# A change to a kernel

A Trainium2 kernel in Tile for eight cores. Each change is traced through the code before it is run; then its result is given, and at the end why.

## The inputs

From the reference program:

~~~python
D_MODEL = 1024
BATCH = 1
SEQ = 2048
DEPTH = 1
CTX_LEN = 256
GRID_W = 64
MIX_WIDTH = D_MODEL
CONV_WIDTH = MIX_WIDTH // 2
RG_WIDTH = MIX_WIDTH - CONV_WIDTH
CONV_K = 31
CONV_PAD = (CONV_K - 1) // 2
RG_CONV_K = 4
RG_PAD_L = RG_CONV_K // 2
RG_PAD_R = RG_CONV_K - 1 - RG_PAD_L
RG_HEADS = 8
RG_HEAD_DIM = RG_WIDTH // RG_HEADS
RG_C = 8.0
FFN_DIM = ((11 * D_MODEL // 4 + 127) // 128) * 128
FFN_CONV_K = 3
N_MOD = 6
LN_EPS = 1e-5
DEEPNORM_ALPHA = (2.0 * DEPTH) ** 0.25
DEEPNORM_BETA = (8.0 * DEPTH) ** -0.25
COL_CONV_GATE = CONV_WIDTH
COL_RG_X = 2 * CONV_WIDTH
COL_RG_GATE = 2 * CONV_WIDTH + RG_WIDTH
IN_COLS = 2 * CONV_WIDTH + 2 * RG_WIDTH
kernel_name = "hybrid_conformer_rglru_dit_trunk"
~~~

The reference program's inputs, by name, type and shape, before any split over the cores:

~~~text
x: bfloat16 [1, 2048, 1024]
c: bfloat16 [1, 1024]
ctx: bfloat16 [1, 256, 1024]
c_ctx: bfloat16 [1024]
w_ada: bfloat16 [1, 1024, 6144]
b_ada: bfloat16 [1, 6144]
w_in: bfloat16 [1, 1024, 2048]
conv_w: bfloat16 [1, 31, 512]
conv_b: bfloat16 [1, 512]
conv_ln_g: bfloat16 [1, 512]
conv_ln_b: bfloat16 [1, 512]
rg_conv_w: bfloat16 [1, 4, 512]
rg_conv_b: bfloat16 [1, 512]
rg_wa: bfloat16 [1, 2, 8, 64, 64]
rg_ba: bfloat16 [1, 2, 512]
rg_wx: bfloat16 [1, 2, 8, 64, 64]
rg_bx: bfloat16 [1, 2, 512]
rg_lambda: bfloat16 [1, 2, 512]
w_out: bfloat16 [1, 1024, 1024]
ln1_g: bfloat16 [1, 1024]
ln1_b: bfloat16 [1, 1024]
ffn_up: bfloat16 [1, 1024, 5632]
ffn_dw: bfloat16 [1, 3, 3, 5632]
ffn_dw_b: bfloat16 [1, 5632]
ffn_down: bfloat16 [1, 2816, 1024]
ln2_g: bfloat16 [1, 1024]
ln2_b: bfloat16 [1, 1024]
~~~

## The kernel

This version passes the check below. Parts that the changes do not touch are left out, as marked.

~~~python
from concourse import bass, mybir
from concourse.libnrt import PhysicalAddress, get_dma_mask_from_physical, logical_to_physical_core_id
from concourse.masks import make_identity
BF = mybir.dt.bfloat16
F32 = mybir.dt.float32
A = mybir.ActivationFunctionType
O = mybir.AluOpType
E = mybir.EngineType
G = [list(range(8))]
ALPHA = 2.0 ** 0.25
EPS = 1e-5
DBG = None
def input_shard_spec():
    s8 = ("core_a", "core_b", "hbm")
    return {
        "x": (None, s8, None),
        "ctx": (None, s8, None),
        "conv_w": (None, None, s8),
        "conv_b": (None, s8),
        "rg_conv_w": (None, None, s8),
        "rg_conv_b": (None, s8),
        "rg_wa": (None, None, s8, None, None),
# ... lines 23 to 27 left out
def kernel(tc, ins, outs):
    nc = tc.nc
    with tc.manual_schedule(engines={E.PE, E.Activation, E.DVE, E.Pool}):
        body(tc, nc, ins, outs[0])
def body(tc, nc, ins, out):
    def dbg(name, ap):
        if DBG is None:
            return
        d = nc.dram_tensor(name, list(ap.shape), ap.dtype)
        nc.sync.dma_start(out=d[tuple(slice(None) for _ in ap.shape)], in_=ap)
        DBG.append(name)
    def xchg(dst, items):
        with tc.collective(replica_groups=G, shared_outs=[dst], sems=1) as cc:
            (r,) = cc.sems
            tot = 0
            for o, i, form, pat, sizes in items:
                tot += cc.remote_dma_broadcast_einops(o, i, remote_sem=r, sizes=sizes, **{form: pat})
            cc.wait_inc(r, tot, acquire=[dst])
    def a2a(dst, o, i):
        xchg(dst, [(o, i, "rearrange", "R p S c -> S p R c", None)])
    def gather(dst, o, i):
        xchg(dst, [(o, i, "repeat", "R p f -> S p R f", None)])
# ... lines 50 to 54 left out
    ):
        def bank(i, dt=F32, shape=None):
            return pp.tile(shape or [128, 512], dt, name=f"pb{i}", tag=f"pb{i}")
        def hold(ap):
            nc.vector.memset(ap, 0.0)
        ident = cp.tile([128, 128], BF, name="ident")
        make_identity(nc, ident[:])
        eps = cp.tile([128, 1], F32, name="eps")
        nc.vector.memset(eps[:], EPS)
        ones_bd = cp.tile([128, 128], BF, name="ones_bd")
# ... lines 65 to 67 left out
        id64 = cp.tile([128, 64], BF, name="id64")
        nc.vector.tensor_tensor(id64[:], ident[:, 0:64], ident[:, 64:128], O.add)
        id32 = cp.tile([128, 32], BF, name="id32")
        nc.vector.tensor_tensor(id32[:], id64[:, 0:32], id64[:, 32:64], O.add)
        WU = cp.tile([128, 8, 704], BF, name="WU")
        DW = cp.tile([128, 6, 9, 32], BF, name="DW")
        DWB = cp.tile([128, 4, 6], F32, name="DWB")
        P3c = cp.tile([128, 32], F32, name="P3c")
        A2 = cp.tile([128, 8, 4], F32, name="A2")
        A2f = A2[:].rearrange("p r b -> p (r b)")
        LT = cp.tile([128, 2, 1024], BF, name="LT")
        LTd = LT[:, :, 0:512]
        h2s = cp.tile([128, 2, 8, 128], BF, name="h2s")
        xr1 = cp.tile([128, 2, 1024], BF, name="xr1")
        A2b = cp.tile([128, 32], BF, name="A2b")
        junk = cp.tile([128, 1], F32, name="junk")
        def warm(func):
            nc.scalar.activation(junk[:], eps[:], func)
        def heat(n, bs):
            for i in range(n):
                mm(bank(bs[i % 2])[:], lhsT=ident[:], rhs=ident[:].unsqueeze(1).to_broadcast([128, 4, 128]), start=True, stop=True)
        with tc.sbuf_pool(name="mix", bufs=1) as mp:
            cin = mp.tile([128, 2, 8], BF, name="cin")
# ... lines 91 to 93 left out
            wadaA = mp.tile([128, 8, 256], BF, name="wadaA")
            nc.sync.dma_start(out=wadaA[:], in_=wada_src[:, :, bass.ds(pid * 256, 256)])
            PbA = mp.tile([2, 128], BF, name="PbA")
# ... lines 97 to 99 left out
            x_sb = mp.tile([128, 2, 1024], BF, name="x_sb", tag="x_sb")
# ... lines 101 to 105 left out
            ctx_sb = mp.tile([32, 1024], BF, name="ctx_sb")
            nc.scalar.dma_start(out=ctx_sb[:], in_=ins["ctx"][0])
            warm(A.Silu)
            win = [mp.tile([128, 8, 512], BF, name=f"win{i}", tag=f"win{i}") for i in range(4)]
            win_src = ins["w_in"][0].rearrange("(k p) n -> p k n", p=128)
            def load_win(i, n):
                c0 = 256 * n
                nc.sync.dma_start(
                    out=win[i][:, :, c0 : c0 + 256], in_=win_src[:, :, 512 * i + c0 : 512 * i + c0 + 256]
                )
            load_win(2, 0)
            P1 = mp.tile([40, 128], BF, name="P1")
# ... lines 118 to 125 left out
            XL = mp.tile([128, 2056], BF, name="XL")
            XC = mp.tile([128, 264], BF, name="XC")
# ... lines 128 to 131 left out
            U = mp.tile([128, 8, 158], BF, name="U")
            nc.gpsimd.memset(U[0:64, 0, 0:15], 0.0)
            nc.gpsimd.memset(U[64:128, 7, 143:158], 0.0)
            A1 = mp.tile([128, 8, 4], F32, name="A1")
            YC = mp.tile([128, 8, 128], BF, name="YC")
            YH = mp.tile([128, 8, 128], BF, name="YH")
# ... lines 138 to 142 left out
            def send(dsts, items):
                r, tot = next(sems), 0
                for o, i, form, pat, sizes in items:
                    tot += cc.remote_dma_broadcast_einops(o, i, remote_sem=r, sizes=sizes, **{form: pat})
                cc.wait_inc(r, tot, acquire=dsts)
            def send_a2a(dst, o, i):
                send([dst], [(o, i, "rearrange", "R p S c -> S p R c", None)])
            def send_gather(dst, i):
                send([dst], [(dst, i, "repeat", "R p f -> S p R f", None)])
            WA = mp.tile([128, 2, 128], BF, name="WA")
            nc.vector.memset(WA[:], 0.0)
            WAc = mp.tile([128, 2, 64], BF, name="WAc")
            wadaB = mp.tile([128, 8, 512], BF, name="wadaB", tag="wadaB")
            P3 = mp.tile([32, 128], BF, name="P3")
            P3a = mp.tile([4, 128], BF, name="P3a")
            P2 = mp.tile([9, 2, 352], BF, name="P2")
            PB = mp.tile([6, 128], BF, name="PB")
            nc.gpsimd.memset(PB[:], 0.0)
            def load_wadaB():
                nc.vector.tensor_copy(wadaB[:, 0, 0:512:256], rx[:, 7, 0:2])
                for n in range(2):
                    c0 = 256 * n
                    nc.sync.dma_start(
                        out=wadaB[:, :, c0 : c0 + 256], in_=wada_src[:, :, bass.ds(2048 + c0 + pid * 512, 256)]
                    )
                nc.sync.dma_start(
                    out=P3a[:],
                    in_=ins["b_ada"][:, bass.ds(2048 + pid * 512, 512)].rearrange("o (m n) -> (o m) n", m=4),
                )
            def load_params():
                hold(P3[0:8, 0:2])
                for i, nm in enumerate(["ln1_g", "ln1_b"]):
                    nc.sync.dma_start(out=P3[8 * i : 8 * i + 8, :], in_=ins[nm][0, :].rearrange("(k p) -> k p", p=128))
                for i, nm in enumerate(["conv_ln_g", "conv_ln_b"]):
                    nc.sync.dma_start(
                        out=P3[16 + 8 * i : 24 + 8 * i, :].rearrange("r (q c) -> r q c", q=2),
                        in_=ins[nm][0, :].rearrange("(r c) -> r c", c=64).unsqueeze(1).to_broadcast([8, 2, 64]),
                    )
                nc.sync.dma_start(
                    out=P2[:],
                    in_=ins["ffn_dw"][0].rearrange("a b (g c) -> (a b) g c", g=2)[:, :, bass.ds(pid * 352, 352)],
                )
                for g in range(2):
                    b_src = ins["ffn_dw_b"]
                    nc.sync.dma_start(
                        out=PB[3 * g : 3 * g + 2, :],
                        in_=b_src[0, bass.ds(2816 * g + pid * 352, 256)].rearrange("(i c) -> i c", c=128),
                    )
                    nc.sync.dma_start(
                        out=PB[3 * g + 2 : 3 * g + 3, 0:96], in_=b_src[:, bass.ds(2816 * g + 256 + pid * 352, 96)]
                    )
            wo_src = ins["w_out"][0].rearrange("(r p) d -> p r d", p=64)
            WO = {}
            def load_wo(i, t):
                WO[i] = mp.tile([128, 4, 1024], BF, name=f"WO{i}", tag=t)
                hold(WO[i][:, 0, 0:2])
                for q in range(2):
                    nc.sync.dma_start(out=WO[i][64 * q : 64 * q + 64], in_=wo_src[:, 4 * i : 4 * i + 4, :])
            up_src = ins["ffn_up"][0].rearrange("(k p) (g n) -> p k g n", p=128, g=2)
            def load_late():
                hold(WU[:, 0, 0:704:64])
                for g in range(2):
                    for c0, n, d0 in ((0, 256, 256 * g), (256, 64, 512 + 64 * g), (320, 32, 640 + 32 * g)):
                        nc.sync.dma_start(out=WU[:, :, d0 : d0 + n], in_=up_src[:, :, g, bass.ds(pid * 352 + c0, n)])
                hold(LT[:, :, 0])
                for i, nm in enumerate(["ln1_g", "ln1_b"]):
                    nc.sync.dma_start(out=LT[:, i, :], in_=ins[nm][:, :].to_broadcast([128, 1024]))
            cc16 = mp.tile([128, 2, 8], BF, name="cc16")
            nc.scalar.activation(cc16[:], cin[:], A.Silu)
            ptb = bank(3, BF, [128, 1024])
            nc.tensor.transpose(ptb[:, 0:2], PbA[:], ident[0:2, 0:2])
            bA = mp.tile([128, 2], F32, name="bA")
            nc.vector.tensor_copy(bA[:], ptb[:, 0:2])
            a1p = bank(4)
            for m in range(2):
                for j in range(8):
# ... lines 219 to 225 left out
            a1 = mp.tile([128, 4], F32, name="a1")
# ... lines 227 to 238 left out
            A1f = A1[:].rearrange("p r (b c) -> p (r b) c", b=2)
            warm(A.Softplus)
            xT = mp.tile([128, 8, 2, 128], BF, name="xT")
            ctxT = mp.tile([128, 8, 32], BF, name="ctxT")
            for q in range(2):
                tp = bank(q, BF, [128, 8, 128])
                for k in range(8):
                    nc.tensor.transpose(tp[:, k, :], x_sb[:, q, 128 * k : 128 * k + 128], ident[:])
                for h in range(2):
                    nc.vector.tensor_copy(xT[:, :, h, 64 * q : 64 * q + 64], tp[:, :, 64 * h : 64 * h + 64])
            tpc = bank(2, BF, [128, 8, 128])
            for k in range(8):
                nc.tensor.transpose(tpc[:, k, 0:32], ctx_sb[:, 128 * k : 128 * k + 128], ident[0:32, 0:32])
            nc.vector.tensor_copy(ctxT[:], tpc[:, :, 0:32])
            hT = mp.tile([128, 8, 2, 144], BF, name="hT")
# ... lines 254 to 260 left out
            ctm = mp.tile([128, 8, 32], BF, name="ctm")
            nc.gpsimd.tensor_tensor(ctm[:], ctxT[:], A1f[:, 8:16, 1:2].to_broadcast([128, 8, 32]), O.mult)
            for h in range(2):
# ... lines 264 to 268 left out
                )
            pt1 = bank(5, BF, [128, 1024])
            nc.tensor.transpose(pt1[:, 0:40], P1[:], ident[0:40, 0:40])
            P1c = mp.tile([128, 40], F32, name="P1c")
            nc.vector.tensor_copy(P1c[:], pt1[:, 0:40])
            CW = mp.tile([128, 2, 64], BF, name="CW")
            for p in range(2):
                for o in range(2):
                    sl = slice(64 * o, 64 * o + 64)
                    c = 31 + 2 * p + o
                    nc.vector.tensor_scalar(CW[sl, p, :], id64[sl, :], P1c[sl, c : c + 1], None, O.mult)
            sp = mp.tile([128, 4], F32, name="sp")
            nc.scalar.activation(sp[:, 0:1], P1c[:, 39:40], A.Softplus, scale=-1.0)
            warm(A.Tanh)
            nc.vector.tensor_scalar(sp[:, 1:2], sp[:, 0:1], -4.0, None, O.mult)
            nc.vector.tensor_scalar(sp[:, 2:3], sp[:, 0:1], 4.0, None, O.mult)
            hb2 = mp.tile([128, 2], F32, name="hb2")
            nc.vector.tensor_scalar(hb2[:], P1c[:, 37:39], 0.5, None, O.mult)
            for d in range(2):
                sl = slice(64 * d, 64 * d + 64)
                nc.vector.tensor_copy(WA[sl, :, sl], WAc[sl])
            ax = mp.tile([128, 2, 1024], BF, name="ax")
            nc.vector.tensor_scalar(ax[:], x_sb[:], ALPHA, None, O.mult)
            CD = mp.tile([128, 31, 64], BF, name="CD")
            P1h = mp.tile([128, 31], F32, name="P1h")
            nc.vector.tensor_scalar(P1h[:], P1c[:, 0:31], 0.5, None, O.mult)
            nc.gpsimd.tensor_tensor(
                CD[:],
                id64[:].unsqueeze(1).to_broadcast([128, 31, 64]),
                P1h[:].unsqueeze(2).to_broadcast([128, 31, 64]),
                O.mult,
            )
            for n in range(5):
                mm(bank(6 + n % 2)[:], lhsT=ident[:], rhs=x_sb[:, 0, 0:512], start=True, stop=True)
            rx = mp.tile([128, 8, 144], BF, name="rx")
            for g, (s0, n) in enumerate(((0, 3), (3, 3), (6, 2))):
                ps = bank(g)
                pv = ps[:, 0:432].rearrange("p (s c) -> p s c", s=3)
                for s in range(n):
                    w0 = 64 * (s0 + s)
                    for k in range(8):
                        for h in range(2):
                            mm(
                                pv[64 * h : 64 * h + 64, s, :],
                                lhsT=win[2][:, k, w0 : w0 + 64],
                                rhs=hT[:, k, h, :],
                                start=k == 0,
                                stop=k == 7,
                            )
                nc.scalar.copy(rx[:, s0 : s0 + n, :], pv[:, 0:n, :])
            pat = "R (h p) S c -> S p R h c"
            send(
                [XL[:], XC[:]],
                [
                    (
                        t[64 * o : 64 * o + 64, 2 - o : n + 2 - o].rearrange("p (R h c) -> p R h c", R=8, h=2),
                        rx[:, :, c0 : c0 + cn],
                        "rearrange",
                        pat,
                        {"h": 2},
                    )
                    for o in range(2)
                    for t, n, c0, cn in ((XC, 256, 128, 16), (XL, 2048, 0, 128))
                ],
            )
            load_wadaB()
            hold(win[3][:, 0, 0:512:256])
            load_win(3, 0)
            load_wo(2, "win2")
            load_win(3, 1)
            us = mp.tile([128, 8, 128], BF, name="us")
            tg = mp.tile([128, 8, 128], BF, name="tg")
            def proj_h(w, half, b, mid=None):
                ps = bank(b).rearrange("p (s c) -> p s c", s=4)
                for s in range(4):
                    if s == 2 and mid is not None:
                        mid()
                    w0 = 64 * (4 * half + s)
                    for k in range(8):
                        for h in range(2):
                            mm(
                                ps[64 * h : 64 * h + 64, s, :],
                                lhsT=win[w][:, k, w0 : w0 + 64],
                                rhs=hT[:, k, h, 0:128],
                                start=k == 0,
                                stop=k == 7,
                            )
                return ps
            def cg(half, mid=None):
                ps = proj_h(1, half, 4 + half, mid)
                nc.scalar.activation(tg[:, 4 * half : 4 * half + 4, :], ps, A.Tanh, scale=0.5)
            def cv(half, mid):
                ps = proj_h(0, half, (6, 5)[half], mid)
                sl = slice(4 * half, 4 * half + 4)
                nc.vector.scalar_tensor_tensor(us[:, sl, :], tg[:, sl, :], 1.0, ps, O.add, O.mult)
            pgate = {}
            def gate_mm(half):
                pg = bank((6, 5)[half]).rearrange("p (s c) -> p s c", s=4)
                for s in range(4):
                    w0 = 64 * (4 * half + s)
                    for k in range(8):
                        for q in range(2):
                            mm(
                                pg[64 * q : 64 * q + 64, s, :],
                                lhsT=win[3][:, k, w0 : w0 + 64],
                                rhs=hT[:, k, :, 64 * q : 64 * q + 64],
                                start=k == 0,
                                stop=k == 7,
                            )
                pgate[half] = pg
            L = 2304
            xr = mp.tile([128, L], BF, name="xr")
            ta = mp.tile([128, L], F32, name="ta")
            av = mp.tile([128, L], F32, name="av")
            u1 = mp.tile([128, L], BF, name="u1")
            hs = mp.tile([128, L], BF, name="hs")
            chunks = [(0, 256)] + [(256 + 512 * c, 512) for c in range(4)]
            A2s, TI = {}, {}
            def rg_conv(c):
                c0, n = chunks[c]
                src, t0, T = (XC, 0, 256) if c0 == 0 else (XL, c0 - 256, 2048)
                pc = bank((0, 1, 0, 1, 3)[c])
                for p in range(2):
                    f = src[:, t0 + 2 * p : t0 + 2 * p + n]
                    e = T - t0 + 2 * p
                    b = src[:, e - n : e][:, ::-1]
                    mm(pc[0:64, 0:n], lhsT=CW[:, p, :], rhs=f, start=p == 0, stop=p == 1)
                    mm(pc[64:128, 0:n], lhsT=CW[:, p, :], rhs=b, start=p == 0, stop=p == 1)
                sl = slice(c0, c0 + n)
                nc.vector.tensor_scalar(xr[:, sl], pc[:, 0:n], P1c[:, 36:37], None, O.add)
            def rg_a2(c):
                c0, n = chunks[c]
                sl = slice(c0, c0 + n)
                a2 = A2s[c] = mp.tile([128, 512], F32, name="a2", bufs=2)
                nc.gpsimd.tensor_tensor(a2[:, 0:n], av[:, sl], av[:, sl], O.mult)
            def rg_gates(c, now=True):
                c0, n = chunks[c]
                sl = slice(c0, c0 + n)
                pa = bank((2, 3, 2, 0, 2)[c])
                px = bank((7, 4, 7, 1, 7)[c])
                mm(pa[:, 0:n], lhsT=WA[:, 0, :], rhs=xr[:, sl], start=True, stop=True)
                mm(px[:, 0:n], lhsT=WA[:, 1, :], rhs=xr[:, sl], start=True, stop=True)
                nc.scalar.activation(ta[:, sl], pa[:, 0:n], A.Tanh, scale=0.5, bias=hb2[:, 0:1])
                ti = TI[c] = mp.tile([128, 512], BF, name="ti", bufs=3)
                nc.scalar.activation(ti[:, 0:n], px[:, 0:n], A.Tanh, scale=0.5, bias=hb2[:, 1:2])
                nc.scalar.activation(av[:, sl], ta[:, sl], A.Exp, scale=sp[:, 1:2], bias=sp[:, 1:2])
                if now:
                    rg_a2(c)
                nc.scalar.activation(ta[:, sl], ta[:, sl], A.Tanh, scale=sp[:, 2:3], bias=sp[:, 2:3])
            def rg_u(c):
                c0, n = chunks[c]
                sl = slice(c0, c0 + n)
                nc.vector.scalar_tensor_tensor(u1[:, sl], TI[c][:, 0:n], 1.0, xr[:, sl], O.add, O.mult)
                nc.vector.scalar_tensor_tensor(ta[:, sl], A2s[c][:, 0:n], 1.0, ta[:, sl], O.add, O.mult)
            def rg_scan(c):
                c0, n = chunks[c]
                sl = slice(c0, c0 + n)
                sq = mp.tile([128, 512], BF, name="sq", bufs=5)
                nc.scalar.activation(sq[:, 0:n], ta[:, sl], A.Sqrt, scale=0.25)
                e = nc.vector if c < 2 else nc.gpsimd
                e.tensor_tensor(u1[:, sl], u1[:, sl], sq[:, 0:n], O.mult)
                init = 0.0 if c0 == 0 else hs[:, c0 - 1 : c0]
                nc.vector.tensor_tensor_scan(hs[:, sl], av[:, sl], u1[:, sl], init, O.mult, O.add)
            cps = []
            def conv_taps(k0, k1):
                if not cps:
                    cps.extend([bank(3), bank(4)])
                for k in range(k0, k1):
                    for h in range(2):
                        for q in range(2):
                            mm(
                                cps[h][64 * q : 64 * q + 64, :],
                                lhsT=CD[64 * h : 64 * h + 64, k, :],
                                rhs=U[64 * h : 64 * h + 64, :, 64 * q + k : 64 * q + k + 64],
                                start=k == 0,
                                stop=k == 30,
                            )
            def ada2():
                pb = bank(3, BF, [128, 1024])
                nc.tensor.transpose(pb[:, 32:36], P3a[:], ident[0:4, 0:4])
                a2p = bank(5)
                for m in range(4):
                    for j in range(8):
                        mm(
                            a2p[:, m : m + 1],
                            lhsT=wadaB[:, j, 128 * m : 128 * m + 128],
                            rhs=cc16[:, 0:1, j],
                            start=j == 0,
                            stop=j == 7,
                        )
                P3b = mp.tile([128, 4], F32, name="P3b")
                nc.vector.tensor_copy(P3b[:], pb[:, 32:36])
                a2c = mp.tile([128, 4], F32, name="a2c")
                nc.vector.tensor_tensor(a2c[:], a2p[:, 0:4], P3b[:], O.add)
                send_gather(A2[:], a2c[:])
            G1r = mp.tile([128, 1024], BF, name="G1r")
            G2r = cp.tile([128, 1024], BF, name="G2r")
            def bcast_row(o, c0, bs):
                for e in range(2):
                    pg = bank(bs[e])
                    for k in range(4):
                        c = c0 + 4 * e + k
                        mm(
                            pg[:, 128 * k : 128 * k + 128],
                            lhsT=A2b[:, c : c + 1].to_broadcast([128, 128]),
                            rhs=ident[:],
                            start=True,
                            stop=True,
                        )
                    nc.scalar.copy(o[:, 512 * e : 512 * e + 512], pg[:])
            def fold(e, i, j):
                e.tensor_tensor(WO[i][:, j], WO[i][:, j], G1r[:], O.mult)
            DWc = cp.tile([128, 6, 10], F32, name="DWc")
            DWn = cp.tile([128, 6], F32, name="DWn")
            dwp = []
            def dw_a():
                P2x = mp.tile([9, 2, 128], BF, name="P2x")
                nc.vector.tensor_copy(P2x[:, 0, :].rearrange("p (g c) -> p g c", g=2), P2[:, :, 256:320])
                for g in range(2):
                    for o in range(2):
                        c0 = 64 * (1 - g) + 32 * o
                        nc.vector.tensor_copy(P2x[:, 1, c0 : c0 + 32], P2[:, g, 320:352])
                return P2x
            def dw_in(P2x):
                pb = bank(7, BF, [128, 1024])
                dwp.append(pb)
                blocks = [P2[:, 0, 0:128], P2[:, 0, 128:256], P2[:, 1, 0:128], P2[:, 1, 128:256], P2x[:, 0, :], P2x[:, 1, :]]
                for b in range(6):
                    nc.tensor.transpose(pb[:, 10 * b : 10 * b + 9], blocks[b], ident[0:9, 0:9])
                nc.tensor.transpose(pb[:, 64:70], PB[:], ident[0:6, 0:6])
                nc.tensor.transpose(pb[:, 96:128], P3[:], ident[0:32, 0:32])
            def dw_out():
                pb = dwp[0]
                nc.vector.tensor_copy(DWc[:, :, 0:9], pb[:, 0:60].rearrange("p (b r) -> p b r", r=10)[:, :, 0:9])
                nc.vector.tensor_copy(DWn[:], pb[:, 64:70])
                nc.vector.tensor_copy(P3c[:], pb[:, 96:128])
            def u_halo():
                nc.vector.tensor_copy(U[64:128, :, 0:15], U[0:64, :, 128:143])
                nc.vector.tensor_copy(U[0:64, :, 143:158], U[64:128, :, 15:30])
                nc.vector.tensor_copy(U[0:64, 1:8, 0:15], U[64:128, 0:7, 128:143])
                nc.vector.tensor_copy(U[64:128, 0:7, 143:158], U[0:64, 1:8, 15:30])
            cg(0)
            cg(1, lambda: (rg_conv(0), rg_conv(1), rg_gates(0)))
            cv(0, lambda: (rg_gates(1), rg_u(0), rg_conv(2), rg_conv(3)))
            rg_gates(2)
            rg_u(1)
            rg_conv(4)
            cv(1, lambda: rg_gates(3, False))
            send_a2a(U[:], U[:, :, 15:143], us[:])
            rg_a2(3)
            rg_gates(4)
            rg_u(2)
            ada2()
            gate_mm(0)
            u_halo()
            load_params()
            load_wo(3, "win1")
            load_wo(0, "win0")
            load_wo(1, "wadaB")
            rg_u(3)
            conv_taps(0, 8)
            nc.vector.tensor_copy(A2b[:], A2f)
            rg_u(4)
            warm(A.Sqrt)
            for c in range(5):
                rg_scan(c)
            bcast_row(G1r[:], 0, (0, 1))
            conv_taps(8, 31)
            warm(A.Gelu_apprx_tanh)
            gate = mp.tile([128, 8, 128], BF, name="gate")
            nc.scalar.activation(gate[:, 0:4, :], pgate[0], A.Gelu_apprx_tanh)
            fold(nc.gpsimd, 3, 0)
            yv = mp.tile([128, 8, 2, 64], BF, name="yv")
            for h in range(2):
                nc.scalar.activation(
                    yv[:, :, h, :], cps[h][:].rearrange("p (s t) -> p s t", s=8), A.Identity, bias=P1c[:, 35:36]
                )
            send_a2a(YC[:], YC[:], yv[:].rearrange("p s h t -> p s (h t)"))
            ysq = mp.tile([128, 8, 128], BF, name="ysq")
            hsum = mp.tile([128, 8, 128], BF, name="hsum")
            fw = hs[:, 256:L].rearrange("p (b sh q t) -> p b sh q t", b=2, sh=8, q=2)
            bw = hs[:, 256:L][:, ::-1].rearrange("p (b sh q t) -> p b sh q t", b=2, sh=8, q=2)
            P2x = dw_a()
            for b in range(2):
                ph = bank(b)
                for q in range(2):
                    mm(ph[64 * q : 64 * q + 64, :], lhsT=ident[:, 0:64], rhs=fw[:, b, :, q, :], start=True, stop=False)
                for q in range(2):
                    mm(ph[64 * q : 64 * q + 64, :], lhsT=ident[:, 64:128], rhs=bw[:, b, :, q, :], start=False, stop=True)
                nc.vector.tensor_copy(hsum[:, 4 * b : 4 * b + 4, :], ph[:].rearrange("p (s c) -> p s c", s=4))
            send_a2a(YH[:], YH[:], hsum[:])
            block.__exit__(None, None, None)
            gate_mm(1)
            nc.scalar.activation(gate[:, 4:8, :], pgate[1], A.Gelu_apprx_tanh)
            fold(nc.gpsimd, 3, 1)
            for j in (3, 2, 1):
                fold(nc.gpsimd, 1, j)
            for j in range(2):
                fold(nc.vector, 2, j)
            nc.vector.tensor_tensor(ysq[:], YC[:], YC[:], O.mult)
            st = bank(2)
            for r in range(8):
                mm(st[:, 0:128], lhsT=ones_bd[:], rhs=YC[:, r, :], start=r == 0, stop=r == 7)
            m2 = mp.tile([128, 128], F32, name="m2")
            nc.scalar.activation(m2[:], st[:, 0:128], A.Square)
            warm(A.Sqrt)
            st2 = bank(7)
            for r in range(8):
                mm(st2[:, 0:128], lhsT=ones_bd[:], rhs=ysq[:, r, :], start=r == 0, stop=r == 7)
            yrg = mp.tile([128, 8, 128], BF, name="yrg")
            for half in range(2):
                sl = slice(4 * half, 4 * half + 4)
                nc.vector.tensor_tensor(yrg[:, sl], YH[:, sl], gate[:, sl], O.mult)
            load_late()
            var = mp.tile([128, 128], F32, name="var")
            nc.vector.scalar_tensor_tensor(var[:], m2[:], -1.0, st2[:, 0:128], O.mult, O.add)
            nc.scalar.activation(var[:], var[:], A.Sqrt, bias=eps[:])
            warm(A.Silu)
            for j in range(2, 4):
                fold(nc.vector, 2, j)
            t1p = [[bank(0), bank(1)], [bank(3), bank(4)]]
            for q in range(2):
                for dh in range(2):
                    mm(
                        t1p[q][dh][:],
                        lhsT=ident[:],
                        rhs=ax[:, q, 512 * dh : 512 * dh + 512],
                        start=True,
                        stop=False,
                        skip_group_check=True,
                    )
            def w_out(r, last=False):
                y = yrg if r >= 8 else ycv
                for dh in range(2):
                    for q in range(2):
                        mm(
                            t1p[q][dh][:],
                            lhsT=y[64 * q : 64 * q + 64, r % 8, :],
                            rhs=WO[r // 4][64 * q : 64 * q + 64, r % 4, 512 * dh : 512 * dh + 512],
                            start=False,
                            stop=last,
                            skip_group_check=True,
                        )
            for r in (8, 9, 12, 10, 11, 13):
                w_out(r)
            dw_in(P2x)
            dw_out()
            rsb = mp.tile([128, 128], BF, name="rsb")
            with nc.allow_low_precision(reason="the factor multiplies a bf16 operand"):
                nc.vector.reciprocal(rsb[:], var[:])
            for j in range(2, 4):
                fold(nc.vector, 3, j)
            nm = mp.tile([128, 128], BF, name="nm")
            nc.vector.scalar_tensor_tensor(nm[:], st[:, 0:128], -1.0, rsb[:], O.mult, O.mult)
            yn = mp.tile([128, 8, 128], BF, name="yn")
            ycv = mp.tile([128, 8, 128], BF, name="ycv")
            for r0 in range(0, 8, 2):
                sl = slice(r0, r0 + 2)
                nc.vector.tensor_tensor(yn[:, sl], YC[:, sl], rsb[:].unsqueeze(1).to_broadcast([128, 2, 128]), O.mult)
                nc.vector.tensor_tensor(yn[:, sl], yn[:, sl], nm[:].unsqueeze(1).to_broadcast([128, 2, 128]), O.add)
            for r in range(8):
                nc.scalar.activation(
                    ycv[:, r, :], yn[:, r, :], A.Silu, scale=P3c[:, 16 + r : 17 + r], bias=P3c[:, 24 + r : 25 + r]
                )
            warm(A.Sqrt)
            for j in range(2):
                w_out(14 + j)
            for i, j in ((0, 0), (0, 1), (0, 2), (0, 3), (1, 0)):
                fold(nc.vector, i, j)
            dbg("ycv", ycv[:])
            dbg("yrg", yrg[:])
            hg = cp.tile([128, 8], F32, name="hg")
            hb = cp.tile([128, 8], F32, name="hb")
            nc.vector.scalar_tensor_tensor(hg[:], A2f[:, 16:24], 1.0, P3c[:, 0:8], O.add, O.mult)
            nc.vector.scalar_tensor_tensor(hb[:], A2f[:, 16:24], 1.0, P3c[:, 8:16], O.add, O.mult)
            nc.vector.tensor_tensor(hb[:], hb[:], A2f[:, 8:16], O.add)
            for sg in range(4):
                for i in range(4):
                    p = 32 * ((i + sg) % 4)
                    nc.gpsimd.tensor_copy(DWB[p : p + 32, sg, :], DWn[32 * i : 32 * i + 32, :])
            for r in range(8):
                w_out(r, r == 7)
            bst = cp.tile([128, 2, 2, 6], F32, name="bst")
            mv = cp.tile([128, 2, 2], F32, name="mv")
            sd = cp.tile([128, 2, 3], F32, name="sd")
            xh = cp.tile([128, 2, 1024], BF, name="xh")
            def stats(q):
                for dh in range(2):
                    nc.vector.bn_stats(bst[:, q, dh, :], t1p[q][dh][:])
                nc.vector.bn_aggr(mv[:, q, :], bst[:, q])
                nc.scalar.activation(sd[:, q, 0:1], mv[:, q, 1:2], A.Sqrt, bias=eps[:])
            def inv(q):
                nc.vector.reciprocal(sd[:, q, 1:2], sd[:, q, 0:1])
                nc.vector.scalar_tensor_tensor(sd[:, q, 2:3], mv[:, q, 0:1], -1.0, sd[:, q, 1:2], O.mult, O.mult)
            def norm(q):
                nc.scalar.activation(xh[:, q, 512:1024], t1p[q][1][:], A.Identity, scale=sd[:, q, 1:2], bias=sd[:, q, 2:3])
                nc.vector.tensor_scalar(xh[:, q, 0:512], t1p[q][0][:], sd[:, q, 1:2], sd[:, q, 2:3], O.mult, O.add)
            def h2_out(q):
                tp = [bank(b, BF, [128, 5, 128]) for b in ((2, 5), (6, 7))[q]]
                for k in range(8):
                    nc.tensor.transpose(tp[k // 5][:, k % 5, :], xh[:, q, 128 * k : 128 * k + 128], ident[:])
                for k in range(8):
                    o, i = h2s[:, q, k, :], tp[k // 5][:, k % 5, :]
                    if k >= 5:
                        nc.scalar.activation(o, i, A.Identity, scale=hg[:, k : k + 1], bias=hb[:, k : k + 1])
                    else:
                        nc.vector.tensor_scalar(o, i, hg[:, k : k + 1], hb[:, k : k + 1], O.mult, O.add)
            bcast_row(G2r[:], 24, (6, 7))
            stats(0)
            inv(0)
            norm(0)
            h2_out(0)
            stats(1)
            heat(8, (0, 1))
            inv(1)
            norm(1)
            h2_out(1)
        with tc.sbuf_pool(name="ffn", bufs=1) as fp:
            HH = [fp.tile([128, 8, 512], BF, name="H2", tag="H2", bufs=4) for _ in range(4)]
            order = (0, 2, 1, 3)
            H2 = {}
            def h2_gather(n):
                i = order[n]
                v = HH[n][:].rearrange("p R (k c) -> p R k c", k=8)
                H2[i] = v
                xchg(v, [(v, h2s[:, i % 2, :, 64 * (i // 2) : 64 * (i // 2) + 64], "repeat", "R p k t -> S p R k t", None)])
            h2_gather(0)
            z = [fp.tile([128, 34, 66], BF, name=f"z{b}") for b in range(5)]
            zs = fp.tile([128, 18, 66], BF, name="zs")
            for t in z:
                nc.gpsimd.memset(t[:, 0, :], 0.0)
                nc.gpsimd.memset(t[:, 33, :], 0.0)
                nc.gpsimd.memset(t[:, :, 0:1], 0.0)
                nc.gpsimd.memset(t[:, :, 65:66], 0.0)
            nc.gpsimd.memset(zs[:], 0.0)
            for n in range(1, 4):
                h2_gather(n)
            for b in range(6):
                nc.gpsimd.tensor_tensor(
                    DW[:, b],
                    id32[:].unsqueeze(1).to_broadcast([128, 9, 32]),
                    DWc[:, b, 0:9].unsqueeze(2).to_broadcast([128, 9, 32]),
                    O.mult,
                )
            nc.vector.tensor_scalar(LT[:], LT[:], ALPHA, None, O.mult)
            for q in range(2):
                nc.gpsimd.tensor_tensor(xr1[:, q], xh[:, q], LT[:, 0, :], O.mult)
                nc.gpsimd.tensor_tensor(xr1[:, q], xr1[:, q], LT[:, 1, :], O.add)
            XR = fp.tile([128, 4, 512], BF, name="XR")
            for h in range(2):
                for e in range(2):
                    n = 2 - h
                    nc.sync.dma_start(
                        out=XR[64 * e : 64 * e + 64, 2 * h : 2 * h + n],
                        in_=xr1[64 * h : 64 * h + 64, 0:n, 512 * e : 512 * e + 512],
                    )
            for s in range(2):
                for e in range(4):
                    nc.sync.dma_start(
                        out=XR[32 * e : 32 * e + 32, 3, 256 * s : 256 * s + 256],
                        in_=xr1[64 + 32 * s : 96 + 32 * s, 1, 256 * e : 256 * e + 256],
                    )
            act = [fp.tile([128, 8, 256], BF, name=f"act{b}") for b in range(3)]
            actR = [fp.tile([128, 8, 256], BF, name=f"actR{b}") for b in range(3)]
            WD = fp.tile([128, 3, 8, 1024], BF, name="WD")
            zero = fp.tile([128, 32], BF, name="zero")
            nc.gpsimd.memset(zero[:], 0.0)
            warm(A.Gelu_apprx_tanh)
            nb = [0]
            def up(n, b, nbanks=8):
                i = order[n]
                ps = bank(nb[0] % nbanks)
                nb[0] += 1
                if b < 5:
                    for k in range(8):
# ... lines 744 to 749 left out
                        )
                    nc.scalar.copy(z[b][:, 1 + i : 33 : 4, 1:65], ps[:].rearrange("p (R t) -> p R t", R=8))
                    return
                for k in range(8):
                    for g in range(2):
                        for rg in range(2):
# ... lines 756 to 762 left out
                            )
                nc.scalar.copy(zs[:, 1 + i : 17 : 4, 1:65], ps[:, 0:256].rearrange("p (R t) -> p R t", R=4))
            acu = fp.tile([128, 2048], F32, name="acu")
            acg = fp.tile([128, 2048], F32, name="acg")
            def tap_args(acc, b, tap):
                dy, dx = divmod(tap, 3)
                src = z[b][:, dy : dy + 32, dx : dx + 64]
                return acc[:].rearrange("p (r t) -> p r t", t=64), src, DWc[:, b, tap : tap + 1]
            def tap_v(acc, b, tap, first=False):
                o, src, w = tap_args(acc, b, tap)
                if first:
                    nc.vector.tensor_scalar(o, src, w, None, O.mult)
                else:
                    nc.vector.scalar_tensor_tensor(o, src, w, o, O.mult, O.add)
            def tap_p(tap, first=False):
                o, src, w = tap_args(acu, 0, tap)
                if first:
                    nc.scalar.activation(o, src, A.Copy, scale=w)
                else:
                    pr = fp.tile([128, 32, 64], BF, name="pr", bufs=2)
                    nc.scalar.activation(pr[:], src, A.Copy, scale=w)
                    nc.gpsimd.tensor_tensor(o, o, pr[:], O.add)
            def fold_wd(x0, x1):
                for x in range(x0, x1):
                    nc.vector.tensor_tensor(WD[:, x // 8, x % 8], WD[:, x // 8, x % 8], G2r[:], O.mult)
            def load_wd(b):
                if b == 0:
                    nc.sync.dma_start(out=WD[:, 0], in_=wd_src[0:128])
                    return
                for p in range(4):
                    i = (p + 3 * (pid // 2)) % 4
                    if b == 2:
                        i = i % 3
                    nc.sync.dma_start(out=WD[32 * p : 32 * p + 32, b], in_=wd_src[bass.ds(128 * b + i * 32, 32)])
# ... lines 797 to 831 left out
            ge0 = fp.tile([128, 2048], BF, name="ge0")
            def tile_mm(ps, sg, i, zt, zg, db, tap, r0):
                dy, dx = divmod(tap, 3)
                p, q = 32 * ((i + sg) % 4), 32 * zg
                mm(
                    ps[sg][p : p + 32, :],
                    lhsT=DW[q : q + 32, db, tap, :],
                    rhs=zt[q : q + 32, r0 + dy : r0 + dy + 8, dx : dx + 64],
                    start=tap == 0,
                    stop=tap == 8,
                )
            def conv(b):
                ps = [bank(4 + i) for i in range(4)]
                for tap in range(9):
                    for sg in range(4):
                        for i in range(4):
                            tile_mm(ps, sg, i, z[b], i, b, tap, 8 * sg)
                return ps
            def rest(gate):
                ps = [bank(4 + i) for i in range(4)]
                for sg in range(4):
                    p = 32 * ((3 + sg) % 4)
                    mm(ps[sg][p : p + 32, :], lhsT=zero[p : p + 32, :], rhs=z[4][p : p + 32, 0:8, 0:64], start=True, stop=True)
                for tap in range(9):
                    for sg in range(4):
                        for i in range(2):
                            tile_mm(ps, sg, i, z[4], 2 * gate + i, 4, tap, 8 * sg)
                        tile_mm(ps, sg, 2, zs, 2 * (1 - gate) + sg // 2, 5, tap, 8 * (sg % 2))
                return ps
            def gelu(pg, b, sg):
                ge = fp.tile([128, 512], BF, name="ge", bufs=8)
                nc.scalar.activation(ge[:], pg[sg][:], A.Gelu_apprx_tanh, bias=DWB[:, sg, 3 + b : 4 + b])
                return ge
            def gmul(pu, b, sg, ge):
                nc.vector.scalar_tensor_tensor(
                    act[b][:, 2 * sg : 2 * sg + 2, :].rearrange("p c t -> p (c t)"),
                    pu[sg][:],
                    DWB[:, sg, b : b + 1],
                    ge[:],
                    O.add,
                    O.mult,
                )
# ... lines 874 to 880 left out
            up(3, 3, 4)
            nc.scalar.activation(ge0[:], acg[:], A.Gelu_apprx_tanh, bias=DWn[:, 3:4])
            pur = rest(0)
            fold_wd(20, 24)
# ... lines 885 to 901 left out
            def piece(i):
                return (i, 0, 64, 2) if i < 3 else (3, 32 * (i - 3), 32, 4)
            def down(i, b, first=False, last=False):
                row, t0, nt, parts = piece(i)
                w = 1024 // parts
                if first:
                    dn[i] = bank(i)[:, 0:w]
                    x0 = 256 * (i - 3) if i >= 3 else 0
                    mm(dn[i], lhsT=ident[:], rhs=XR[:, row, x0 : x0 + w], start=True, stop=False, skip_group_check=True)
# ... lines 911 to 920 left out
            def finish(i):
# ... lines 922 to 925 left out
                bs = fp.tile([128, 4, 6], F32, name="bs", bufs=2)
                v2 = fp.tile([128, 4], F32, name="v2", bufs=2)
# ... lines 928 to 933 left out
                nc.vector.bn_aggr(v2[:, 0:2], bs[:, 0:parts])
                nc.scalar.activation(v2[:, 2:3], v2[:, 1:2], A.Sqrt, bias=eps[:])
                fs = fp.tile([128, w], BF, name=f"fs{w}", bufs=2)
                ft = fp.tile([128, w], F32, name="ft")
# ... lines 938 to 940 left out
                if parts == 2:
                    FN = HH[i][:]
                else:
                    FN = HH[3][:, 4 * i - 12 : 4 * i - 8].rearrange("p a (b f) -> p (a b) f", b=2)
# ... lines 945 to 968 left out
            def send1():
                n = cc.remote_dma_broadcast_einops(
                    actR[1][:], act[1][:], remote_sem=cc.sems[5], rearrange="R p S c -> S p R c"
                )
                cc.wait_inc(cc.sems[5], n, acquire=[actR[1][:]])
# ... lines 974 to 997 left out
~~~

## The check

Each version is built for the chip and then run in the instruction-level simulator with its race detector on. The run must end, and the outputs must be finite and agree with the reference within bounds. A version can fail by a data race, a semaphore race, a deadlock, NaN or inf, wrong values, a read of memory that it has not written, or a refusal by the build. The simulator fills memory that was never written with NaN and refuses most reads of bytes that still belong to an earlier tile. Tile gives a tile its slot at its first write; tiles of one tag take their slots in the order in which the code first writes them, while other ready work may be reordered; a deadlock over slots is found when the kernel is built.

## Change 1, to the kernel above

~~~diff
--- before.py
+++ after.py
@@ -362,9 +362,11 @@
                 sl = slice(4 * half, 4 * half + 4)
                 nc.vector.scalar_tensor_tensor(us[:, sl, :], tg[:, sl, :], 1.0, ps, O.add, O.mult)
             pgate = {}
-            def gate_mm(half):
-                pg = bank((6, 5)[half]).rearrange("p (s c) -> p s c", s=4)
-                for s in range(4):
+            def gate_mm(half, part):
+                if part == 0:
+                    pgate[half] = bank((6, 5)[half]).rearrange("p (s c) -> p s c", s=4)
+                pg = pgate[half]
+                for s in range(2 * part, 2 * part + 2):
                     w0 = 64 * (4 * half + s)
                     for k in range(8):
                         for q in range(2):
@@ -375,7 +377,6 @@
                                 start=k == 0,
                                 stop=k == 7,
                             )
-                pgate[half] = pg
             L = 2304
             xr = mp.tile([128, L], BF, name="xr")
             ta = mp.tile([128, L], F32, name="ta")
@@ -519,7 +520,7 @@
             rg_gates(4)
             rg_u(2)
             ada2()
-            gate_mm(0)
+            gate_mm(0, 0)
             u_halo()
             load_params()
             load_wo(3, "win1")
@@ -534,9 +535,8 @@
                 rg_scan(c)
             bcast_row(G1r[:], 0, (0, 1))
             conv_taps(8, 31)
+            gate_mm(0, 1)
             warm(A.Gelu_apprx_tanh)
-            gate = mp.tile([128, 8, 128], BF, name="gate")
-            nc.scalar.activation(gate[:, 0:4, :], pgate[0], A.Gelu_apprx_tanh)
             fold(nc.gpsimd, 3, 0)
             yv = mp.tile([128, 8, 2, 64], BF, name="yv")
             for h in range(2):
@@ -544,6 +544,8 @@
                     yv[:, :, h, :], cps[h][:].rearrange("p (s t) -> p s t", s=8), A.Identity, bias=P1c[:, 35:36]
                 )
             send_a2a(YC[:], YC[:], yv[:].rearrange("p s h t -> p s (h t)"))
+            gate = mp.tile([128, 8, 128], BF, name="gate")
+            nc.scalar.activation(gate[:, 0:4, :], pgate[0], A.Gelu_apprx_tanh)
             ysq = mp.tile([128, 8, 128], BF, name="ysq")
             hsum = mp.tile([128, 8, 128], BF, name="hsum")
             fw = hs[:, 256:L].rearrange("p (b sh q t) -> p b sh q t", b=2, sh=8, q=2)
@@ -555,37 +557,41 @@
                     mm(ph[64 * q : 64 * q + 64, :], lhsT=ident[:, 0:64], rhs=fw[:, b, :, q, :], start=True, stop=False)
                 for q in range(2):
                     mm(ph[64 * q : 64 * q + 64, :], lhsT=ident[:, 64:128], rhs=bw[:, b, :, q, :], start=False, stop=True)
-                nc.vector.tensor_copy(hsum[:, 4 * b : 4 * b + 4, :], ph[:].rearrange("p (s c) -> p s c", s=4))
+                nc.scalar.copy(hsum[:, 4 * b : 4 * b + 4, :], ph[:].rearrange("p (s c) -> p s c", s=4))
             send_a2a(YH[:], YH[:], hsum[:])
             block.__exit__(None, None, None)
-            gate_mm(1)
-            nc.scalar.activation(gate[:, 4:8, :], pgate[1], A.Gelu_apprx_tanh)
+            dw_in(P2x)
             fold(nc.gpsimd, 3, 1)
             for j in (3, 2, 1):
                 fold(nc.gpsimd, 1, j)
-            for j in range(2):
-                fold(nc.vector, 2, j)
+            fold(nc.vector, 2, 0)
+            dw_out()
+            fold(nc.vector, 2, 1)
             nc.vector.tensor_tensor(ysq[:], YC[:], YC[:], O.mult)
             st = bank(2)
             for r in range(8):
                 mm(st[:, 0:128], lhsT=ones_bd[:], rhs=YC[:, r, :], start=r == 0, stop=r == 7)
             m2 = mp.tile([128, 128], F32, name="m2")
+            warm(A.Sqrt)
             nc.scalar.activation(m2[:], st[:, 0:128], A.Square)
-            warm(A.Sqrt)
+            gate_mm(1, 0)
             st2 = bank(7)
             for r in range(8):
                 mm(st2[:, 0:128], lhsT=ones_bd[:], rhs=ysq[:, r, :], start=r == 0, stop=r == 7)
+            gate_mm(1, 1)
+            fold(nc.vector, 2, 2)
             yrg = mp.tile([128, 8, 128], BF, name="yrg")
-            for half in range(2):
+            def yrg_half(half):
                 sl = slice(4 * half, 4 * half + 4)
                 nc.vector.tensor_tensor(yrg[:, sl], YH[:, sl], gate[:, sl], O.mult)
+            yrg_half(0)
             load_late()
             var = mp.tile([128, 128], F32, name="var")
             nc.vector.scalar_tensor_tensor(var[:], m2[:], -1.0, st2[:, 0:128], O.mult, O.add)
             nc.scalar.activation(var[:], var[:], A.Sqrt, bias=eps[:])
+            nc.scalar.activation(gate[:, 4:8, :], pgate[1], A.Gelu_apprx_tanh)
             warm(A.Silu)
-            for j in range(2, 4):
-                fold(nc.vector, 2, j)
+            fold(nc.vector, 2, 3)
             t1p = [[bank(0), bank(1)], [bank(3), bank(4)]]
             for q in range(2):
                 for dh in range(2):
@@ -609,32 +615,36 @@
                             stop=last,
                             skip_group_check=True,
                         )
-            for r in (8, 9, 12, 10, 11, 13):
-                w_out(r)
-            dw_in(P2x)
-            dw_out()
             rsb = mp.tile([128, 128], BF, name="rsb")
             with nc.allow_low_precision(reason="the factor multiplies a bf16 operand"):
                 nc.vector.reciprocal(rsb[:], var[:])
-            for j in range(2, 4):
-                fold(nc.vector, 3, j)
             nm = mp.tile([128, 128], BF, name="nm")
             nc.vector.scalar_tensor_tensor(nm[:], st[:, 0:128], -1.0, rsb[:], O.mult, O.mult)
             yn = mp.tile([128, 8, 128], BF, name="yn")
             ycv = mp.tile([128, 8, 128], BF, name="ycv")
-            for r0 in range(0, 8, 2):
+            def yn_pair(r0):
                 sl = slice(r0, r0 + 2)
                 nc.vector.tensor_tensor(yn[:, sl], YC[:, sl], rsb[:].unsqueeze(1).to_broadcast([128, 2, 128]), O.mult)
                 nc.vector.tensor_tensor(yn[:, sl], yn[:, sl], nm[:].unsqueeze(1).to_broadcast([128, 2, 128]), O.add)
+            yrg_half(1)
+            fold(nc.vector, 3, 2)
+            yn_pair(0)
+            fold(nc.vector, 3, 3)
+            yn_pair(2)
+            fold(nc.vector, 0, 0)
+            fold(nc.vector, 0, 1)
+            yn_pair(4)
+            fold(nc.vector, 0, 2)
+            yn_pair(6)
+            fold(nc.vector, 0, 3)
+            fold(nc.vector, 1, 0)
+            for r in range(8, 16):
+                w_out(r)
             for r in range(8):
                 nc.scalar.activation(
                     ycv[:, r, :], yn[:, r, :], A.Silu, scale=P3c[:, 16 + r : 17 + r], bias=P3c[:, 24 + r : 25 + r]
                 )
             warm(A.Sqrt)
-            for j in range(2):
-                w_out(14 + j)
-            for i, j in ((0, 0), (0, 1), (0, 2), (0, 3), (1, 0)):
-                fold(nc.vector, i, j)
             dbg("ycv", ycv[:])
             dbg("yrg", yrg[:])
             hg = cp.tile([128, 8], F32, name="hg")
~~~

### Trace

1. The hunks in order.
 - `gate_mm(half, part)`: `part == 0` allocates pb6 (half 0) or pb5 (half 1) into `pgate[half]`. Each call runs two values of `s`.
 - The early call becomes `gate_mm(0, 0)`.
 - `gate_mm(0, 1)` follows `conv_taps(8, 31)`. The `gate` tile and its first Gelu move behind the YC send.
 - The `hsum` copies out of pb0 and pb1 move from DVE to ScalarE.
 - `dw_in` (pb7) moves ahead of `st`, `dw_out` lands between folds (2,0) and (2,1), `warm(A.Sqrt)` precedes the Square, and `gate_mm(1, 0)` and `gate_mm(1, 1)` surround `st2`.
 - `yrg_half` is split, and the second gate Gelu goes after the Sqrt of `var`.
 - The `w_out` calls for 8..15 become one loop, and the DVE folds interleave with `yn_pair`.

2. Index coverage of `gate_mm`. `range(2 * part, 2 * part + 2)` gives s = 0, 1 and then 2, 3. For half 0, `w0` is 0, 64, then 128, 192; for half 1 it is 256, 320, then 384, 448. Columns 0..255 come from `load_win(3, 0)` and 256..511 from `load_win(3, 1)`, both issued before `cg(0)`. All four 128-column slices of each bank are written before a Gelu reads them: `gate_mm(0, 1)` precedes the read of `pgate[0]`, and `gate_mm(1, 1)` the read of `pgate[1]`. The dictionary entry exists at part 1 because part 0 ran first.

3. Does splitting a bank's groups over time harm accumulation? In pb6, s=1 ends with k=7, `stop`, before s=2 issues k=0 with `start`. The Trainium skill's PSUM page says that a first matmul clears the bits, not the data, over the bank and the written quadrants. The slices s=0 and s=1 keep their finished sums and receive no later add. The groups q=0 and q=1, open together, write partitions 0..63 and 64..127, which are different quadrants. Nothing is lost.

4. Life of pb6 and pb5. pb6 was last held by `cv(0)`, read by DVE into `us`; the new tile lives until the first gate Gelu. The next user is `bcast_row(G2r[:], 24, (6, 7))`, far later on PE. pb5 runs through `cg(1)`, `cv(1)`, `a2p` (read by DVE into `a2c`), then `pgate[1]`, whose first write is now `gate_mm(1, 0)`. Its next holder is `h2_out(0)`, after the second Gelu in ScalarE's order. No tile is accessed after its successor's first write.

5. pb7 deserves the same care, since the order of two tiles is swapped. Previously `px` of `rg_gates(4)`, then `st2`, then `dw_in`; now `px`, `dw_in`, `st2`. `dw_in` waits for ScalarE's `ti` read of chunk 4, traced much earlier. `st2 = bank(7)` has its first write after `dw_out`, whose three copies are on DVE before `ysq`. So PE's `st2` waits for DVE's `dw_out`, which waits for PE's `dw_in` and, ahead of it on DVE, `fold(nc.vector, 2, 0)`. That fold needs WO[2] and G1r, both of earlier origin. There is no loop.

6. Operands of the moved `dw_in(P2x)`: P2, P3 and PB are loaded in `load_params()`, and P2x by `dw_a()` on DVE before the hsum loop. P3 is covered in rows 0..7, 8..15, 16..23 and 24..31; PB is memset and then loaded. Tile places waits on those DMAs. P3c, DWc and DWn are written sooner than before, and their readers (`ycv`, `hg`, `DWB` among them) stay later. All are written under those names before a read.

7. Could the in-order engines cross-wait around the statistics?
 - PE: hsum mm, `dw_in`, `st`, `gate_mm(1,0)`, `st2`, `gate_mm(1,1)`, t1p opening, `w_out(8..15)`.
 - DVE: fold(2,0), `dw_out`, fold(2,1), `ysq`, fold(2,2), `yrg_half(0)`, holds of `load_late`, `var`, fold(2,3), reciprocal, `nm`, `yrg_half(1)`, then folds and `yn_pair`.
 - ScalarE: yv, Gelu 0, hsum copies, warm Sqrt, Square, Sqrt of `var`, Gelu 1, warm Silu, ycv.
 
 `yrg_half(0)` needs Gelu 0 and YH. `var` needs Square and `st2`; `st2` needs `ysq`, earlier on DVE. Sqrt needs `var`; reciprocal needs Sqrt; `yrg_half(1)` needs Gelu 1, which needs `gate_mm(1,1)`, which waits for nothing after `st2`. `w_out(8)` needs yrg and the fold (2,0), and `w_out(8..15)` together need the folds of WO[2] and WO[3]; no DVE item listed waits on `w_out`. Each edge points back to earlier work, so the sequence drains.

8. Does ScalarE's hsum copy close a cycle with the sends? It follows Gelu 0, which needs `gate_mm(0, 1)`, on PE ahead of the hsum matmuls. The YH send still follows YC, with `next(sems)` taken in the same order, so each semaphore keeps its counts. Neither local source needs a remote arrival. The setup of the block is left out, but its calls keep their order. A ScalarE fp32 PSUM read with bf16 SBUF output is legal.

9. t1p reuse of pb0, pb1, pb3, pb4: pb0 and pb1 now wait for ScalarE's hsum copies rather than DVE's; pb3 and pb4 for the yv reads. Both precede on ScalarE anything that waits for t1p. `st` in pb2 is read by Square and by `nm`; pb2's next writer is `h2_out(0)`.

10. Coverage of folds. Pool: (3,0), (3,1), (1,3), (1,2), (1,1), unchanged. DVE: (2,0..3), (3,2), (3,3), (0,0..3), (1,0). That is 16 blocks, each once. `w_out` covers 8..15, then 0..7 with `last` at 7; the sum order changes harmlessly. `yn_pair` gets 0, 2, 4, 6, and the ycv activations follow all four. `ycv` is defined before the first `w_out(r)` with r < 8.

11. Functions on ScalarE: `warm(A.Sqrt)` now precedes Square, and Gelu follows Sqrt. The Trainium skill's ScalarE page says that the compiler back end puts a table load before every activation that needs one, so only time is spent. No new tile is added and no shape changes, so space is as before.

12. Weighing: no fault was found. The riskiest new access is the write of `st2` into pb7 behind the moved `dw_in`, closed by `dw_out()` standing on DVE before `ysq`. A pass is forecast, with the remaining doubt in the omitted block setup.

Verdict before the run: it passes the check (chance of passing: 92 in 100).

### Result

The version passed the check.

## Why change 1 passed

A near version read memory that it had not written, or went out of bounds:

~~~text
concourse.bass_interp.WorkerFailure: Worker process crashed during simulation: 1 (exit code 1), 2 (exit code 1), 3 (exit code 1), 4 (exit code 1), 5 (exit code 1), 6 (exit code 1), 7 (exit code 1), 8 (exit code 1)
Worker 1 raised RuntimeError: Attempt to read data for sbuf tensor yrg_1256 (id: 97) accessed memory that's uninitialized
(The other workers' errors are in this exception's `raised`, and on stderr.)
~~~

From that version to this one:

~~~diff
--- before.py
+++ after.py
@@ -616,6 +616,4 @@
                             skip_group_check=True,
                         )
-            for r in range(8, 16):
-                w_out(r)
             rsb = mp.tile([128, 128], BF, name="rsb")
             with nc.allow_low_precision(reason="the factor multiplies a bf16 operand"):
@@ -641,4 +639,6 @@
             fold(nc.vector, 0, 3)
             fold(nc.vector, 1, 0)
+            for r in range(8, 16):
+                w_out(r)
             for r in range(8):
                 nc.scalar.activation(
~~~

The place most easily broken is `w_out(r)` for r = 12..15. It reads `yrg[64 * q : 64 * q + 64, r % 8, :]`, slices 4..7, which only `yrg_half(1)` writes; r = 8..11 read slices 0..3 from `yrg_half(0)`. The change splits the old two-trip loop, so the second half is written late, after `nm`. Here the loop `for r in range(8, 16):` stands below `yrg_half(1)` and below `fold(nc.vector, 3, 3)`, so every slice and every folded block of WO[2] and WO[3] has its writer earlier in the code. A reader gets a wait only for writers traced before it; that rule decides the case and rests on how dependencies are recorded in code order.

The near version differs only in that loop, which stood above `rsb`, before `yrg_half(1)`. The message reports a read of uninitialized memory in tensor `yrg_1256`. It names no slice or instruction; the pair is likely `w_out(12)` and the missing write of slice 4. The same placement would also have multiplied by `WO[3][:, 2]` and `WO[3][:, 3]` before their folds (not run beyond the stop). In the kernel before the change, both halves of `yrg` were written before the first `w_out`.

On a chip. No chip run of this version is shown, and a pass in the simulator leaves that open.

The trace in hindsight. The forecast was right. Step 7 comes nearest to deciding it: it lists `yrg_half(1)` and the folds on DVE and says `w_out(8)` needs yrg, but tests only for a cycle and never sets slices 4..7 against r = 12..15. Step 12 names `st2` in pb7 as riskiest; the near run shows that the place of the `w_out` loop was a real risk too. Step 8 is false in "Neither local source needs a remote arrival": `yv` comes from `conv_taps` over U, acquired by `send_a2a(U[:], ...)`, and `hsum` from `hs`, computed from the received XL and XC. Those arrivals are ordered earlier, so no cycle follows. Step 8 also rested on the left-out block setup; the pass settles that doubt in the simulator.

To carry over. When one producer loop is split into halves and one half is moved later, map each consumer's slice index to the half that writes it, and check that the writer and any in-place scaling of the other operand stand above it in the code.
